# A change to a kernel

A Trainium2 kernel in raw Bass. Each change is traced through the code before it is run; then its result is given, and at the end why.

## The inputs

From the reference program:

~~~python
D_MODEL = 1024
BATCH = 1
SEQ = 256
DEPTH = 2
CHUNK = 64
WINDOW = 128
WIN_CHUNKS = WINDOW // CHUNK
WIN_KEYS = WIN_CHUNKS * CHUNK
ATTN_WIDTH = D_MODEL // 2
POOL_WIDTH = D_MODEL - ATTN_WIDTH
HEAD_DIM = 64
N_Q_HEADS = ATTN_WIDTH // HEAD_DIM
N_KV_HEADS = 2
Q_PER_KV = N_Q_HEADS // N_KV_HEADS
KV_WIDTH = N_KV_HEADS * HEAD_DIM
POOL_WINDOWS = (2, 4, 8, 16)
N_POOL_GROUPS = len(POOL_WINDOWS)
POOL_GROUP_WIDTH = POOL_WIDTH // N_POOL_GROUPS
IN_WIDTH = ATTN_WIDTH + 2 * KV_WIDTH + POOL_WIDTH
D_FF = 2816
N_EXPERTS = 8
TOP_K = 2
N_DENSE = (DEPTH + 1) // 2
N_MOE = DEPTH // 2
RMS_EPS = 1e-6
kernel_name = "hybrid_swa_sink_pool_moe_sandwich"
_drawn_inputs = setup_inputs
def setup_inputs(seed: int = 0) -> dict:
    key = jax.random.key(seed)
    ks = jax.random.split(key, 20)
    f = jnp.float32
    def nrm(k, shape, fan_in):
        return jax.random.normal(k, shape, f) * (fan_in ** -0.5)
    def gain(k, shape):
        return 1.0 + 0.1 * jax.random.normal(k, shape, f)
    return {
        "x": jax.random.normal(ks[0], (BATCH, SEQ, D_MODEL), f),
        "pre_mix_gain": gain(ks[1], (DEPTH, D_MODEL)),
        "w_in": nrm(ks[2], (DEPTH, D_MODEL, IN_WIDTH), D_MODEL),
        "attn_sinks": jax.random.normal(ks[3], (DEPTH, N_Q_HEADS), f),
        "pool_w": nrm(ks[4], (DEPTH, N_POOL_GROUPS, POOL_GROUP_WIDTH, POOL_GROUP_WIDTH), POOL_GROUP_WIDTH),
        "pool_scale": gain(ks[5], (DEPTH, POOL_WIDTH)),
        "attn_out_gain": gain(ks[6], (DEPTH, ATTN_WIDTH)),
        "pool_out_gain": gain(ks[7], (DEPTH, POOL_WIDTH)),
        "w_out": nrm(ks[8], (DEPTH, D_MODEL, D_MODEL), D_MODEL),
        "post_mix_gain": gain(ks[9], (DEPTH, D_MODEL)),
        "pre_ffn_gain": gain(ks[10], (DEPTH, D_MODEL)),
        "post_ffn_gain": gain(ks[11], (DEPTH, D_MODEL)),
        "dense_w_gate": nrm(ks[12], (N_DENSE, D_MODEL, D_FF), D_MODEL),
        "dense_w_up": nrm(ks[13], (N_DENSE, D_MODEL, D_FF), D_MODEL),
        "dense_w_down": nrm(ks[14], (N_DENSE, D_FF, D_MODEL), D_FF),
        "moe_router": nrm(ks[15], (N_MOE, D_MODEL, N_EXPERTS), D_MODEL),
        "moe_w_gate": nrm(ks[16], (N_MOE, N_EXPERTS, D_MODEL, D_FF), D_MODEL),
        "moe_w_up": nrm(ks[17], (N_MOE, N_EXPERTS, D_MODEL, D_FF), D_MODEL),
        "moe_w_down": nrm(ks[18], (N_MOE, N_EXPERTS, D_FF, D_MODEL), D_FF),
    }
def setup_inputs(seed=0):
    import zlib
    import numpy as np
    out = dict(_drawn_inputs(seed))
    spreads = {}
    factors = {}
    for name, (base, spread) in spreads.items():
        noise = np.random.default_rng([zlib.crc32(name.encode()), seed]).standard_normal(out[name].shape)
        drawn = base * np.exp(spread * noise) if base else spread * noise
        out[name] = __import__('jax').numpy.asarray(drawn.astype(out[name].dtype))
    for name, factor in factors.items():
        out[name] = (out[name] * factor).astype(out[name].dtype)
    return out
~~~

## The kernel

This version passes the check below. Parts that the changes do not touch are left out, as marked.

~~~python
from contextlib import ExitStack
import concourse.bass as bass
from concourse import mybir
F32 = mybir.dt.float32
F32R = mybir.dt.float32r
I32 = mybir.dt.int32
ACT = mybir.ActivationFunctionType
ALU = mybir.AluOpType
AX = mybir.AxisListType
P = 128
EPS = 1e-6
CHUNK = 64
HEAD_DIM = 64
N_HEADS = 8
POOL_WINDOWS = (2, 4, 8, 16)
PAD = 16
FAR = 2.0 ** 100
NOT_CHOSEN = -4096.0
PRE_MIX, POOL, ATTN, POST_MIX, PRE_FFN, POST_FFN = range(6)
T_MIX, T_OUT, T_FFN = range(3)
B_GU, B_TP, B_MISC, B_Y = 0, 2, 3, 4
B_HT, B_XG = 6, 7
B_LOGITS, B_PLACES, B_COUNTS, B_ALL, B_XG0 = 4, 4, 7, ((0, 1), (5, 6)), (3, 7)
B_XT = {T_MIX: (2, 4), T_OUT: (4, 6), T_FFN: (4, 6)}
B_KV, B_U, B_Q, B_KT, B_POOLED, B_POOL_OUT = (0, 2), (1, 0), (3, 7), 6, (1, 0), 1
B_WARM, B_GAIN_COLS, B_SCALES = 0, 7, 5
B_SCORES, B_ATTN, B_OUT = (4, 6), (4, 2), (0, 2)
AW = HEAD_DIM + 1
def build_trunk(nc, x, pre_mix_gain, w_in, attn_sinks, pool_w, pool_scale, attn_out_gain, pool_out_gain, w_out,
                post_mix_gain, pre_ffn_gain, post_ffn_gain, dense_w_gate, dense_w_up, dense_w_down, moe_router,
                moe_w_gate, moe_w_up, moe_w_down, out):
    _, S, D = x.shape
    DEPTH = w_in.shape[0]
    E, _, F = moe_w_gate.shape[1:]
    KT = D // P
    TT = S // P
    FC = 256
    NCH = F // FC
    HALF = D // 2
    NG = len(POOL_WINDOWS)
# ... lines 41 to 63 left out
    PIECES = 2 * NCH
    WIDE = 2 * FC
# ... lines 66 to 93 left out
    with ExitStack() as ctx:
        def sb(name, shape, dt=F32, at=ctx):
            return at.enter_context(nc.sbuf_tensor(name, shape, dt))
        def sem(name):
            return ctx.enter_context(nc.semaphore(name))
        lead = sb("lead", [P, 96])
        raw_gu = sb("raw_gu", [P, 2, KT, 2 * FC])
        raw_d = sb("raw_d", [P, 2, 2, D])
        hi_gu = sb("hi_gu", [P, 2, KT, 2 * FC], F32R)
        lo_gu = sb("lo_gu", [P, 2, KT, 2 * FC], F32R)
# ... lines 104 to 118 left out
        ident = sb("ident", [P, P])
        ident_r = sb("ident_r", [P, P], F32R)
# ... lines 121 to 125 left out
        recip_count = sb("recip_count", [P, NG, PAD])
# ... lines 127 to 135 left out
        bias = sb("bias", [P, TT, N_HEADS, P], F32R, at=mix)
        means0 = sb("means0", [P, NG, P], at=mix)
        means1 = sb("means1", [P, NG, P], at=mix)
# ... lines 139 to 142 left out
        u_rows = sb("u_rows", [P, TT, HALF], at=mix)
        pooled_t = sb("pooled_t", [P, TT, NG, P], at=mix)
# ... lines 145 to 151 left out
        means_prev = sb("means_prev", [P, NG, PAD], at=mix)
        v_rows = sb("v_rows", [P, TT, 2, AW], at=mix)
        v_mid = sb("v_mid", [P, 2, AW], at=mix)
        row_max = sb("row_max", [P, TT, N_HEADS], at=mix)
        top = sb("top", [P, TT, N_HEADS], at=mix)
        neg_top = sb("neg_top", [P, TT, N_HEADS], at=mix)
        sink_gap = sb("sink_gap", [P, TT, N_HEADS], at=mix)
        sink_exp = sb("sink_exp", [P, TT, N_HEADS], at=mix)
        denom_all = sb("denom_all", [P, TT, N_HEADS], at=mix)
        inv_denom = sb("inv_denom", [P, TT, N_HEADS], at=mix)
        mix.close()
        probs = (probs0, probs1)
        far = u_rows[:, 0, 0:TT * P].rearrange("p (t s) -> p t s", t=TT)
        slope_row = u_rows[:, 0, TT * P:TT * P + N_HEADS]
        band = u_rows[:, 1, :].rearrange("p (g s) -> p g s", g=NG)
        def scores_at(t, s):
            return ps[:, B_SCORES[t] + s // 4, (s % 4) * P:(s % 4 + 1) * P]
        def in_order(keys, t):
# ... lines 170 to 173 left out
        silu = sb("silu", [P, 2, FC])
        hidden = sb("hidden", [P, 2, FC])
# ... lines 176 to 202 left out
        before = sb("before", [P, P], F32R)
# ... lines 204 to 214 left out
        slot = sb("slot", [P, 2, TT, E + 1])
# ... lines 216 to 238 left out
        ps = ctx.enter_context(nc.psum_tensor("ps", [P, 8, 512], F32))
# ... lines 240 to 257 left out
        gu_loaded = [[sem(f"gu_loaded{b}_{h}") for h in range(2)] for b in range(2)]
# ... lines 259 to 263 left out
        gu_hi_done = sem("gu_hi_done")
        gu_lo_done = sem("gu_lo_done")
        gu_used = sem("gu_used")
        d_hi_done = sem("d_hi_done")
        d_lo_done = sem("d_lo_done")
        d_used = sem("d_used")
# ... lines 270 to 275 stand in the diff
        root_done = sem("root_done")
        rstd_done = sem("rstd_done")
# ... lines 278 to 285 left out
        u_mm = sem("u_mm")
# ... lines 287 to 292 left out
        pooled_mm = sem("pooled_mm")
        pooled_copied = sem("pooled_copied")
# ... lines 295 to 364 left out
        onehot_t_copied = sem("onehot_t_copied")
        scattered = sem("scattered")
        expert_added = sem("expert_added")
        out_stored = sem("out_stored")
# ... lines 369 to 374 stand in the diff
            gain_plan += [(2, l, POST_FFN)] if l == 0 else [(1, l, PRE_FFN), (0, l, POST_FFN)]
        def gain_of(l, n):
            at = next(i for i, g in enumerate(gain_plan) if g[1:] == (l, n))
# ... lines 378 to 380 left out
        def gain_level(s, fill):
            fills = [g for g in gain_plan if g[0] == s][:fill + 1]
# ... lines 383 to 392 left out
        def piece(parity, h, columns=None):
            if columns is None:
                return (slice(None), parity, slice(h * KT // 2, (h + 1) * KT // 2))
            return (slice(None), parity, slice(None), slice(columns, columns + FC))
# ... lines 397 to 402 stand in the diff
            if m < M_U1A:
                return slot, h, (slice(None), slot, slice(None), slice(h * FC, (h + 1) * FC))
            if m < M_OUT0A:
                return slot, h, (slice(None), slot, slice(h * KT // 2, (h + 1) * KT // 2), slice(0, FC))
            return slot, h, (slice(None), slot, slice(h * KT // 2, (h + 1) * KT // 2))
        def mix_count(l, m):
            return 2 * use_mix(l, 0) + m + 1
        block = ctx.enter_context(nc.Block())
        @block.sync
        def _(sp):
            def free_piece(use, h):
                if not (isinstance(use, int) and use < 2):
                    sp.wait_ge(gu_lo_done, use * 2 + (h - 3))
            W_IN_COLUMNS = {M_KV: HALF, M_U0: HALF + 2 * P, M_Q0: 0, M_Q1: FC, M_U1A: HALF + 4 * P, M_U1B: HALF + 4 * P}
            def load_mix(l, m):
                slot, h, _ = mix_piece(l, m)
                base = 2 * use_mix(l, 0)
# ... lines 420 to 429 left out
                if free > 0:
                    sp.wait_ge(gu_lo_done, free)
                k0, kn = (0, KT) if m < M_U1A else (h * KT // 2, KT // 2)
                if m < M_U1A:
                    to, c0, n = slice(h * FC, (h + 1) * FC), W_IN_COLUMNS[m], FC
                elif m < M_OUT0A:
                    to, c0, n = slice(0, FC), W_IN_COLUMNS[m], FC
                else:
                    to, c0, n = slice(0, WIDE), (m - M_OUT0A) // 2 * WIDE, WIDE
# ... lines 439 to 487 left out
            def load_piece(i, q, e, j):
# ... lines 489 to 494 left out
                if j < PIECES - 2:
                    k0, kn, c0 = (j % 4) * 2, 2, (j // 4) * WIDE
                else:
                    k0, kn, c0 = (j - (PIECES - 2)) * KT // 2, KT // 2, F - FC
# ... lines 499 to 558 left out
        def _(pool):
            def load_gain(n):
                s, l, what = gain_plan[n]
                fill = gain_of(l, what)[1]
                if fill:
                    _, lf, former = [g for g in gain_plan[:n] if g[0] == s][-1]
# ... lines 565 to 568 left out
                wide = lambda g: g[l:l + 1, :].broadcast_to([P, g.shape[1]])
# ... lines 570 to 575 left out
                    g = {POST_MIX: post_mix_gain, PRE_FFN: pre_ffn_gain, POST_FFN: post_ffn_gain}[what]
                    pool.dma_start(gains[s][:], wide(g)).then_inc(gain_loaded[s], 16)
            def make_masks():
                pool.iota(far, pattern=[[0, TT], [-1, P]], base=0, channel_multiplier=1,
                          allow_small_or_imprecise_dtypes=True).then_inc(masks_made, 1)
                pool.memset(band[:], 1.0).then_inc(masks_made, 1)
                for g, w in enumerate(POOL_WINDOWS):
                    pool.memset(means_prev[:, g, :], 1.0 / w).then_inc(masks_made, 1)
                for s in range(N_HEADS):
                    h = (s % 4) * 2 + s // 4
                    slope = 2.0 ** (-8.0 * (h + 1) / N_HEADS)
                    pool.memset(slope_row[:, s:s + 1], -slope * HEAD_DIM ** 0.5).then_inc(masks_made, 1)
                pool.wait_ge(masks_made, 2 + NG + N_HEADS)
                pool.affine_select(out=band[:], in_=band[:], compare_op=ALU.is_gt, fill=0.0, base=1,
                                   pattern=[[0, NG], [1, P]], channel_multiplier=-1).then_inc(masks_made, 1)
                pool.memset(far[0:CHUNK, 0, CHUNK:P], FAR).then_inc(masks_made, 1)
                pool.iota(far[0:CHUNK, 1, CHUNK:P], pattern=[[-1, CHUNK]], base=P - CHUNK, channel_multiplier=1,
                          allow_small_or_imprecise_dtypes=True).then_inc(masks_made, 1)
                pool.wait_ge(masks_made, MASKS_FILLED)
                for g, w in enumerate(POOL_WINDOWS):
                    pool.affine_select(out=band[:, g, :], in_=band[:, g, :], compare_op=ALU.is_gt, fill=0.0, base=w,
                                       pattern=[[-1, P]], channel_multiplier=1).then_inc(masks_made, 1)
                    pool.affine_select(out=means_prev[:, g, :], in_=means_prev[:, g, :], compare_op=ALU.is_gt, fill=0.0,
# ... lines 599 to 604 stand in the diff
                pool.tensor_copy(v_mid[0:CHUNK, :, 0:HEAD_DIM], v_rows[0:CHUNK, 1, :, 0:HEAD_DIM]).then_inc(v_mid_ready, 1)
                pool.wait_ge(v_mid_ready, 2 * l + 1)
                pool.tensor_copy(v_mid[CHUNK:P, :, 0:HEAD_DIM], v_rows[CHUNK:P, 0, :, 0:HEAD_DIM]).then_inc(v_mid_ready, 1)
            pool.memset(ident[:], 0.0).then_inc(const_made, 1)
            pool.memset(eps[:], EPS).then_inc(const_made, 1)
            pool.wait_ge(const_made, 2)
            pool.affine_select(out=ident[:], in_=ident[:], compare_op=ALU.not_equal, fill=1.0, base=0,
                               pattern=[[-1, P]], channel_multiplier=1).then_inc(const_made, 1)
# ... lines 613 to 618 stand in the diff
            pool.wait_ge(gu_hi_done, 3)
            for n in (0, 1):
# ... lines 621 to 635 left out
            pool.iota(slot_iota[:], pattern=[[1, P]], base=0, channel_multiplier=0,
                      allow_small_or_imprecise_dtypes=True).then_inc(ffn_const_made, 1)
# ... lines 638 to 640 left out
            pool.iota(tok_iota[:], pattern=[[P, TT], [0, 2]], base=0, channel_multiplier=1,
                      allow_small_or_imprecise_dtypes=True).then_inc(ffn_const_made, 1)
            pool.iota(dest0[:], pattern=[[0, TT], [P, E - 1]], base=1, channel_multiplier=0,
                      allow_small_or_imprecise_dtypes=True).then_inc(ffn_const_made, 1)
            pool.wait_ge(ffn_const_made, 6)
            pool.affine_select(out=before0[:], in_=before0[:], compare_op=ALU.is_gt, fill=0.0, base=0,
                               pattern=[[1, P]], channel_multiplier=-1).then_inc(ffn_const_made, 1)
            pool.affine_select(out=tie[:], in_=tie[:], compare_op=ALU.is_gt, fill=0.0, base=0,
                               pattern=[[1, E], [-1, E]], channel_multiplier=0).then_inc(ffn_const_made, 1)
# ... lines 650 to 678 left out
        def _(act):
# ... lines 680 to 690 left out
            def split_half(m, half):
                slot, h, _ = mix_piece(0, m)
# ... lines 693 to 696 left out
                else:
                    act.wait_ge(gu_loaded[slot][h], 32)
                    act.copy(hi_gu[at], raw_gu[at]).then_inc(gu_hi_done, 1)
            def split_mix(l, m):
                slot, h, at = mix_piece(l, m)
                act.wait_ge(gu_loaded[slot][h], 32 * (use_mix(l, m // 2) // 2 + 1))
                if m in (M_Q0, M_Q1) and l:
                    act.wait_ge(d_used, NCH)
                elif m in (M_U1A, M_U1B):
                    act.wait_ge(kv_mm, TT * (l + 1))
                elif m in (M_OUT0A, M_OUT0B):
                    act.wait_ge(q_mm, 2 * (l + 1))
                elif m in (M_OUT1A, M_OUT1B):
                    act.wait_ge(u_mm, 2 * TT * (l + 1))
                act.copy(hi_gu[at], raw_gu[at]).then_inc(gu_hi_done, 1)
            def split_first(l, j):
# ... lines 713 to 719 left out
                act.copy(hi_gu[at], raw_gu[at]).then_inc(gu_hi_done, 1)
            def norm(idx, src, junk_out, n):
# ... lines 722 to 724 left out
                act.activation(root[:, at], sum_sq[:, at], ACT.Sqrt, scale=1.0 / n,
                               bias=eps[:, 0:1]).then_inc(root_done, 1)
            def norm_by_halves(l, n, t, b, junk_rows=junk_squares, ready=lambda h: None):
# ... lines 728 to 736 left out
                act.activation(sum_sq[:, at], second, ACT.Identity, scale=1.0 / D, bias=eps[:, 0:1]).then_inc(sq_done, 1)
                act.wait_ge(sq_done, idx + 1)
                act.activation(root[:, at], first, ACT.Sqrt, scale=1.0 / D, bias=sum_sq[:, at]).then_inc(root_done, 1)
# ... lines 740 to 756 left out
            def copy_kv(l, t):
                act.wait_ge(kv_mm, TT * l + t + 1)
                r = scale_of(norm_id(l, PRE_MIX, t))
                act.activation(k_rows[:, t, :, :, :], ps[:, B_KV[t], 0:P].rearrange("p (g a d) -> p g a d", g=2, a=1)
                               .broadcast_to([P, 2, 2, HEAD_DIM]), ACT.Copy, scale=r).then_inc(kv_copied, 1)
                act.activation(v_rows[:, t, :, 0:HEAD_DIM], ps[:, B_KV[t], P:2 * P].rearrange("p (g d) -> p g d", g=2),
# ... lines 763 to 774 stand in the diff
                for s in range(N_HEADS):
                    act.activation(probs[t][:, s, :], scores_at(t, s), ACT.Exp,
                                   bias=neg_top[:, t, s:s + 1], scale=HEAD_DIM ** -0.5).then_inc(exp_done, 1)
                act.wait_ge(gap_ready, TT * l + t + 1)
                act.activation(sink_exp[:, t, :], sink_gap[:, t, :], ACT.Exp).then_inc(sink_exp_done, 1)
            def copy_probs(l, t):
                act.wait_ge(probs_turned, TT * l + t + 1)
                act.copy(probs[t][:, 0:4, :], ps[:, B_SCORES[t], :].rearrange("p (h k) -> p h k", h=4)
                         ).then_inc(probs_copied_a, 1)
            def head_norm(l, n, t):
# ... lines 785 to 788 left out
                c0 = HALF if n == POOL else 0
# ... lines 790 to 811 left out
            def mixing(l):
# ... lines 813 to 839 left out
                split_mix(l, M_U1A)
                split_mix(l, M_U1B)
                act.wait_ge(scales_spread, l + 1)
                act.copy(scale_rows[:], ps[:, B_SCALES, 0:S]).then_inc(scales_copied, 1)
                if l == 0:
                    act.copy(gain_cols[:, 2 * KT:3 * KT], ps[:, B_SCALES, S:S + KT]).then_inc(gain_cols_ready, 1)
                act.wait_ge(k_turned, l + 1)
                act.copy(k_t[:], ps[:, B_KT, :].rearrange("p (g s) -> p g s", g=2)).then_inc(k_copied, 1)
                split_mix(l, M_OUT0A)
# ... lines 849 to 864 stand in the diff
                split_mix(l, M_OUT1B)
                transposed(l, T_OUT, 1)
# ... lines 867 to 882 left out
                act.copy(router[:, :, 0, :], router_raw[:]).then_inc(router_hi_done, 1)
# ... lines 884 to 899 left out
            def network():
                def split_d(c, m):
# ... lines 902 to 905 left out
                    for k in range(2):
                        act.copy(hi_d[:, k, :], raw_d[:, c % 2, k, :]).then_inc(d_hi_done, 1)
                def turn(chunk, to=ht_hi):
                    act.wait_ge(h_turned, chunk + 1)
                    act.copy(to[:], ps[:, B_TP, :].rearrange("p (k s) -> p k s", k=2)).then_inc(ht_hi_done, 1)
# ... lines 911 to 1060 left out
            def overflow_experts():
                act.wait_ge(last_lo_done, 2)
                act.copy(spare[:, 2:3], eps[:, 0:1]).then_inc(y_copied, 1)
                with act.Fori(0, E // 2) as i:
                    for q in (E, E + 1):
# ... lines 1066 to 1080 left out
                        act.copy(y_sb[:], banks(B_Y, 2)).then_inc(y_copied, 1)
# ... lines 1082 to 1084 left out
            act.wait_ge(const_made, 4)
# ... lines 1086 to 1100 left out
        def _(pe):
# ... lines 1102 to 1138 left out
            def spread_scales(l):
                if l == 0:
                    pe.wait_ge(ffn_rows_loaded, 16)
                    pe.transpose(ps[:, B_SCALES, S:S + KT], gain_rows[0:KT, 1, :], ident[0:KT, 0:KT])
                pe.wait_ge(rstd_done, norm_id(l, PRE_MIX, TT - 1) + 1)
                for t in range(TT):
# ... lines 1145 to 1153 stand in the diff
                return last
            def cols_times(slot, c0, o):
                for k in range(KT):
                    last = mm3(o, hi_gu[:, slot, k, c0:c0 + P], lo_gu[:, slot, k, c0:c0 + P], xt_hi[:, k, :],
                               xt_lo[:, k, :], k == 0, k == KT - 1)
                return last
            def weights_ready(l, m, k):
                if l == 0 and m in (M_KV, M_U0) and k < KT // 2:
                    pe.wait_ge(first_lo, m + 1)
                else:
                    pe.wait_ge(gu_lo_done, mix_count(l, m))
            def kv(l, t, between=None):
                def ready(k):
                    if between and k == KT // 2:
                        between()
                    raw_ready(l, T_MIX, t, k)
# ... lines 1170 to 1183 stand in the diff
                    last = cols_times(use_mix(l, 1) % 2, n * FC + m * P, ps[:, B_Q[n], m * S:(m + 1) * S])
                last.then_inc(q_mm, 1)
            def turn_keys(l):
                pe.wait_ge(kv_copied, 2 * TT * (l + 1))
                for g in range(2):
                    for t in range(TT):
                        last = pe.transpose(in_order(ps[:, B_KT, g * S:(g + 1) * S], t),
                                            k_rows[:, t, g, :, :].rearrange("p a d -> p (a d)"), ident[:])
# ... lines 1192 to 1196 left out
            def score_products(l, t):
                for m in range(4):
                    for r in range(2):
# ... lines 1200 to 1205 left out
                        for c, own in enumerate((keys[:, CHUNK:3 * CHUNK], in_order(keys, 1))):
                            at = slice(c * CHUNK, (c + 1) * CHUNK)
                            last = pe.matmul(scores_at(t, 4 * r + m)[at], q_t[rows64, m, P + c * CHUNK:P + (c + 1) * CHUNK],
                                             own, start=False, stop=True, skip_group_check=True)
                last.then_inc(scores_mm, 1)
            def turn_probs(l, t):
                pe.wait_ge(exp_done, N_HEADS * (TT * l + t + 1))
                for s in range(N_HEADS):
                    last = pe.transpose(scores_at(t, s), probs[t][:, s, :], ident[:])
                last.then_inc(probs_turned, 1)
            def attend(l, t):
                pe.wait_ge(probs_copied_a, TT * l + t + 1)
                pe.wait_ge(probs_copied_v, TT * l + t + 1)
                if t:
# ... lines 1220 to 1240 stand in the diff
                pe.wait_ge(pool_w_loaded, 16 * (l + 1))
                if t:
                    pe.wait_ge(pool_scaled, TT * l + 1)
                for g in range(NG):
                    last = pe.matmul(ps[:, B_POOL_OUT, g * P:(g + 1) * P], pooled_t[:, t, g, :], pool_w_sb[:, g, :],
                                     start=True, stop=True)
                last.then_inc(pool_mm, 1)
            def out_products(l, t, n, after):
                slot = use_mix(l, W_IN_USES + n) % 2
                a = slice(t * P, (t + 1) * P)
                for k in range(KT):
                    if t == 0 and k % (KT // 2) == 0:
                        pe.wait_ge(gu_lo_done, mix_count(l, M_OUT0A + 2 * n + k // (KT // 2)))
# ... lines 1254 to 1264 left out
            def mixing(l):
                if l == 0:
                    pe.wait_ge(zeros_warm, 1)
                    warm(4)
                    turn_raw(l, T_MIX, 0, turn_gains)
                    warm(4)
# ... lines 1271 to 1276 stand in the diff
                    kv(l, 1)
                q(l, 0)
                spread_scales(l)
                turn_keys(l)
# ... lines 1281 to 1287 stand in the diff
                score_biases(0)
# ... lines 1289 to 1305 stand in the diff
                out_products(l, 0, 1, {0: lambda: turn_rows(l, T_OUT, 1)})
                xt_ready(l, T_OUT, 1)
# ... lines 1308 to 1341 left out
            def all_piece(j, t, between=None):
                hi, lo = flat_piece(hi_gu, piece_slot(0, j)), flat_piece(lo_gu, piece_slot(0, j))
                a = slice(t * P, (t + 1) * P)
                pe.wait_ge(gu_lo_done, piece_of(0, 0, j) + (PIECE0 + 1))
# ... lines 1346 to 1393 left out
            def network():
# ... lines 1395 to 1412 left out
                def turn(chunk):
# ... lines 1414 to 1416 left out
                    for t in range(TT):
                        for k in range(2):
                            c0 = k * TT * P + t * P
# ... lines 1420 to 1642 left out
            pe.wait_ge(const_made, 4)
# ... lines 1644 to 1654 left out
        def _(dve):
            steps = [0]
            def link(ins):
                steps[0] += 1
                ins.then_inc(vec_step, 1)
                dve.wait_ge(vec_step, steps[0])
            def split_gu(use, parity, h, columns=None):
                dve.wait_ge(gu_hi_done, use * 2 + (h + 1))
                at = piece(parity, h, columns)
                dve.tensor_tensor(lo_gu[at], raw_gu[at], hi_gu[at].bitcast(F32), ALU.subtract
                                  ).then_inc(gu_lo_done, 1)
            def split_mix(l, m):
                dve.wait_ge(gu_hi_done, mix_count(l, m))
# ... lines 1668 to 1673 stand in the diff
                if half == 0:
                    dve.wait_ge(first_hi, m + 1)
                else:
                    dve.wait_ge(gu_hi_done, mix_count(0, m))
                dve.tensor_tensor(lo_gu[at], raw_gu[at], hi_gu[at].bitcast(F32), ALU.subtract
                                  ).then_inc(first_lo if half == 0 else gu_lo_done, 1)
# ... lines 1680 to 1698 left out
            def scale_of(idx):
                at = norm_column(idx)
                dve.wait_ge(root_done, idx + 1)
                dve.reciprocal(rstd[:, at], root[:, at]).then_inc(rstd_done, 1)
# ... lines 1703 to 1710 left out
            def pre_norm(l, n, t):
                s, fill = gain_of(l, n)
                r = scale_of(norm_id(l, n, t))
                dve.wait_ge(gain_loaded[s], gain_level(s, fill))
                dve.scalar_tensor_tensor(rows[:, t, :], x_res[:, t, :], r, gains[s][:], ALU.mult, ALU.mult
                                         ).then_inc(rows_ready, 1)
            def weighted_halves(l, n, t, b, to=rows):
                s, fill = gain_of(l, n)
                dve.wait_ge(gain_loaded[s], gain_level(s, fill))
                for h in range(2):
# ... lines 1721 to 1723 left out
                    dve.tensor_tensor(to[:, t, cols], ps[:, b + h, :], gains[s][:, cols], ALU.mult).then_inc(vec_step, 1)
                return steps[0]
            def scaled_sum(l, n, t):
                r = scale_of(norm_id(l, n, t))
                for h in range(2):
                    cols = slice(h * HALF, (h + 1) * HALF)
                    dve.scalar_tensor_tensor(x_res[:, t, cols], rows[:, t, cols], r, x_res[:, t, cols], ALU.mult, ALU.add
# ... lines 1731 to 1735 left out
            def post_norm(l, n, t, src):
                s, fill = gain_of(l, n)
                r = scale_of(norm_id(l, n, t))
# ... lines 1739 to 1762 stand in the diff
                link(dve.tensor_reduce(row_max[:, t, :], banks(B_SCORES[t], 2).rearrange("p (s k) -> p s k", k=P), AX.X,
                                       ALU.max))
                sink = sinks[:, l, :].rearrange("p (m r) -> p r m", r=2)
                by = lambda x: x[:, t, :].rearrange("p (r m) -> p r m", r=2)
                link(dve.scalar_tensor_tensor(by(top), by(row_max), HEAD_DIM ** -0.5, sink, ALU.mult, ALU.max))
                dve.tensor_scalar(neg_top[:, t, :], top[:, t, :], -1.0, None, ALU.mult).then_inc(top_ready, 1)
                dve.tensor_tensor(by(sink_gap), sink, by(top), ALU.subtract).then_inc(gap_ready, 1)
# ... lines 1770 to 1773 left out
            def attention_out(l, t):
                dve.wait_ge(attn_mm, TT * l + t + 1)
                dve.wait_ge(sink_exp_done, TT * l + t + 1)
                mixed = ps[:, B_ATTN[t]:B_ATTN[t] + 2, 0:4 * AW].rearrange("p r (m c) -> p r m c", c=AW)
                by = lambda x: x[:, t, :].rearrange("p (r m) -> p r m", r=2)
                link(dve.tensor_tensor(by(denom_all), mixed[:, :, :, HEAD_DIM], by(sink_exp), ALU.add))
                link(dve.reciprocal(inv_denom[:, t, :], denom_all[:, t, :]))
                dve.tensor_tensor(rows[:, t, 0:HALF].rearrange("p (m r d) -> p m r d", r=2, d=HEAD_DIM),
# ... lines 1782 to 1787 stand in the diff
                dve.wait_ge(pool_mm, TT * l + t + 1)
                dve.tensor_tensor(rows[:, t, HALF:D], ps[:, B_POOL_OUT, :], gains[s][:, 0:HALF], ALU.mult
                                  ).then_inc(pool_scaled, 1)
            def head_norm(l, n, t):
                s, fill = gain_of(l, ATTN)
                dve.wait_ge(gain_loaded[s], gain_level(s, fill))
                c0 = HALF if n == POOL else 0
# ... lines 1795 to 1801 left out
            def mixing(l):
                if l == 0:
# ... lines 1804 to 1810 left out
                    split_half(M_U0, 1)
                    split_mix(l, M_Q0)
# ... lines 1813 to 1819 stand in the diff
                    raw_low(l, T_MIX, 0, 1)
                    post_halves(0, POST_FFN, 1, B_Y + 2)
                    split_mix(l, M_Q0)
# ... lines 1823 to 1826 left out
                    split_mix(l, M_Q1)
                split_mix(l, M_U1A)
                split_mix(l, M_U1B)
                copy_q(l, 0)
# ... lines 1831 to 1847 stand in the diff
                split_mix(l, M_OUT1B)
                low_part(l, T_OUT, 1)
# ... lines 1850 to 1876 left out
            def first_hidden(idx):
                _, t, place = FIRST_HIDDEN[idx]
                dve.wait_ge(silu_done, idx + 1)
                dve.scalar_tensor_tensor(hidden[:, place, :], ps[:, FIRST_BANKS[idx], FC:2 * FC], ffn_scale(t),
                                         silu[:, place, :], ALU.mult, ALU.mult).then_inc(h_done, 1)
            def ffn_scale(t):
                return rstd[:, norm_column(norm_id(0, PRE_FFN, t))]
            def network():
                def split_d(c, chunk, between=None):
                    for k in range(2):
# ... lines 1887 to 1892 left out
                        dve.tensor_tensor(lo, raw_d[:, c % 2, k, :], hi.bitcast(F32), ALU.subtract).then_inc(d_lo_done, 1)
                def turn(chunk, hi=ht_hi, lo=ht_lo):
                    dve.wait_ge(ht_hi_done, chunk + 1)
                    dve.tensor_tensor(lo[:], ps[:, B_TP, :].rearrange("p (k s) -> p k s", k=2),
                                      hi[:].bitcast(F32), ALU.subtract).then_inc(ht_lo_done, 1)
# ... lines 1898 to 1932 left out
            def choose():
# ... lines 1934 to 1938 left out
                own = logits[:].rearrange("p t (e a) -> p t e a", a=1).broadcast_to(pairs)
# ... lines 1940 to 1946 left out
            def find_slots():
# ... lines 1948 to 1960 left out
                for t in range(TT):
                    iota = slot_iota[:].rearrange("p (a s) -> p a s", a=1).broadcast_to([P, E - 1, P])
# ... lines 1963 to 2036 left out
            def gathered_lo(i, q, part):
                e = expert_of(i, q)
                b = B_XG0[part] if isinstance(e, int) and e == 0 else B_XG
                ks = slice(part * 4, (part + 1) * 4)
# ... lines 2041 to 2070 left out
            def experts():
# ... lines 2072 to 2090 left out
                for r in range(2, NCH - 1):
                    period(0, q, r, True, True, last=True)
                    if r in (6, 7):
                        t = r - 6
                        dve.wait_ge(early_scaled, t + 1)
                        dve.scalar_tensor_tensor(acc[:, t, :], rows[:, t, :], back_gate[:, 0, t:t + 1], acc[:, t, :],
                                                 ALU.mult, ALU.add).then_inc(early_summed, 1)
# ... lines 2098 to 2106 left out
                for n in range(2):
                    ks = slice(n * 4, (n + 1) * 4)
                    dve.wait_ge(last_hi_done, n + 1)
                    dve.scalar_tensor_tensor(half_of(xt_lo, 0)[:, ks, :], ps[:, B_Y + n, :].rearrange("p (k s) -> p k s", k=4),
                                             slot_gate[:, 0:1], half_of(xt_hi, 0)[:, ks, :].bitcast(F32), ALU.mult,
                                             ALU.subtract).then_inc(last_lo_done, 1)
# ... lines 2113 to 2118 left out
            def finish(t):
                s, fill = gain_of(1, POST_FFN)
                dve.tensor_tensor(rows[:, t, :], acc[:, t, :], gains[s][:], ALU.mult).then_inc(gained, 1)
# ... lines 2122 to 2124 left out
            def overflow_experts():
# ... lines 2126 to 2129 left out
                with dve.Fori(0, E // 2) as i:
                    for q in (E, E + 1):
# ... lines 2132 to 2137 left out
                        dve.tensor_tensor(half_of(xt_lo, q % 2), banks(B_HT, 2).rearrange("p (k s) -> p k s", k=KT),
                                          half_of(xt_hi, q % 2).bitcast(F32), ALU.subtract).then_inc(over_lo_done, 1)
# ... lines 2140 to 2148 left out
                        for t in range(TT):
                            dve.wait_ge(scattered, e * TT + (t + 1))
                            dve.scalar_tensor_tensor(acc[:, t, :], banks(B_HT, 2), gates[:, t, bass.ds(e, 1)],
                                                     acc[:, t, :], ALU.mult, ALU.add).then_inc(expert_added, 1)
                dve.wait_ge(expert_added, TT * E)
# ... lines 2154 to 2163 stand in the diff
                    network()
            count = experts()
# ... lines 2166 to 2189 left out
~~~

## The check

Each version is built for the chip and then run in the instruction-level simulator with its race detector on. The run must end, and the outputs must be finite and agree with the reference within bounds. A version can fail by a data race, a semaphore race, a deadlock, NaN or inf, wrong values, a read of memory that it has not written, or a refusal by the build. The simulator fills memory that was never written with NaN and refuses most reads of bytes that still belong to an earlier tile. The race detector takes semaphore waits and drains, with what follows from them, as order. Queue order serves between TensorE's matmuls and transposes, except in the row-tile case below; on another engine it does not order a compute instruction's write after an earlier compute instruction's read, whatever the distance. It also counts as data races, when nothing orders them, two engines on one PSUM bank and 32-partition quadrant, reads included; two matmuls from different row tiles of one tiling mode into one bank and quadrant; and two Pool instructions in which different Q7 cores both read or both write the same 16 partitions, the cores being counted from each operand's start partition. A wait on an engine's compute instruction covers its earlier compute instructions. Most reads of SBUF or PSUM bytes last written under another tensor's name are refused, padding included.

## Change 1, to the kernel above

~~~diff
--- before.py
+++ after.py
@@ -270,6 +270,7 @@
         const_made = sem("const_made")
         masks_made = sem("masks_made")
         attn_const_made = sem("attn_const_made")
+        counts_inverted = sem("counts_inverted")
         v_mid_ready = sem("v_mid_ready")
         ffn_const_made = sem("ffn_const_made")
         sq_done = sem("sq_done")
@@ -369,6 +370,7 @@
         FINAL = TT * (2 * DEPTH - 1)
         MASKS_FILLED = 2 + NG + N_HEADS + 3
         MASKS = MASKS_FILLED + 2 * NG
+        ATTN_CONSTS = 9 + NG
         gain_plan = []
         for l in range(DEPTH):
             gain_plan += [(1, l, ATTN), (2, l, POOL), (0, l, POST_MIX)]
@@ -397,6 +399,7 @@
         FIRST_BANKS = (B_GU, B_GU + 1, B_MISC, B_GU + 1)
         FIRST_HIDDEN = [(0, 0, 1), (1, 0, 0), (0, 1, 1), (1, 1, 1)]
         U_ORDER = [(0, 0), (1, 0), (0, 1), (1, 1)]
+        EARLY, LATE = range(KT // 2), range(KT // 2, KT)
         M_KV, M_U0, M_Q0, M_Q1, M_U1A, M_U1B, M_OUT0A, M_OUT0B, M_OUT1A, M_OUT1B = range(2 * MIX_USES)
         def mix_piece(l, m):
             slot, h = use_mix(l, m // 2) % 2, m % 2
@@ -599,6 +602,29 @@
                                        base=w - P, pattern=[[-1, PAD]], channel_multiplier=1).then_inc(masks_made, 1)
                 pool.memset(v_rows[:, :, :, HEAD_DIM:AW], 1.0).then_inc(masks_made, 1)
                 pool.memset(v_mid[:, :, HEAD_DIM:AW], 1.0).then_inc(masks_made, 1)
+            def make_constants():
+                pool.tensor_copy(ident_r[:], ident[:]).then_inc(attn_const_made, 1)
+                pool.wait_ge(masks_made, MASKS + 2)
+                opposite = pooled_t[:, 0].rearrange("p g s -> p (g s)")[:, 0:TT * P].rearrange("p (t s) -> p t s", t=TT)
+                pool.tensor_scalar(opposite, far, -1.0, None, ALU.mult).then_inc(attn_const_made, 1)
+                for g, w in enumerate(POOL_WINDOWS):
+                    pool.tensor_scalar(means1[:, g, :], band[:, g, :], 1.0 / w, None, ALU.mult).then_inc(attn_const_made, 1)
+                pool.wait_ge(attn_const_made, 2 + NG)
+                pool.tensor_tensor(far, far, opposite, ALU.max).then_inc(attn_const_made, 1)
+                own = ident[:].rearrange("p (a s) -> p a s", a=1).broadcast_to([P, NG, P])
+                pool.tensor_tensor(means1[:], means1[:], own, ALU.subtract).then_inc(attn_const_made, 1)
+                pool.wait_ge(attn_const_made, 4 + NG)
+                by_head = slope_row.rearrange("p (s a) -> p s a", a=1).broadcast_to([P, N_HEADS, P])
+                for t in range(TT):
+                    pool.tensor_tensor(bias[:, t, :, :], far[:, t:t + 1, :].broadcast_to([P, N_HEADS, P]), by_head, ALU.mult
+                                       ).then_inc(attn_const_made, 1)
+                pool.tensor_copy(means0[:], means1[:]).then_inc(attn_const_made, 1)
+                pool.wait_ge(attn_const_made, 7 + NG)
+                pool.wait_ge(counts_inverted, 1)
+                pool.tensor_tensor(means0[:, :, 0:PAD], band[:, :, 0:PAD], recip_count[:], ALU.mult).then_inc(attn_const_made, 1)
+                pool.wait_ge(attn_const_made, 8 + NG)
+                own = ident[:, 0:PAD].rearrange("p (a s) -> p a s", a=1).broadcast_to([P, NG, PAD])
+                pool.tensor_tensor(means0[:, :, 0:PAD], means0[:, :, 0:PAD], own, ALU.subtract).then_inc(attn_const_made, 1)
             def gather_values(l):
                 pool.wait_ge(masks_made, MASKS + 2)
                 pool.wait_ge(kv_copied, 2 * TT * (l + 1))
@@ -613,6 +639,7 @@
             pool.iota(recip_count[:], pattern=[[0, NG], [1, PAD]], base=1, channel_multiplier=0,
                       allow_small_or_imprecise_dtypes=True).then_inc(const_made, 1)
             make_masks()
+            make_constants()
             pool.dma_start(sinks[:].rearrange("p l h -> p (l h)"),
                            attn_sinks.rearrange("(a l) h -> a (l h)", a=1).broadcast_to([P, DEPTH * N_HEADS])
                            ).then_inc(sinks_loaded, 16)
@@ -763,12 +790,12 @@
                                ACT.Copy, scale=r).then_inc(kv_copied, 1)
             def copy_u(l, t):
                 act.wait_ge(u_mm, 2 * TT * l + U_ORDER.index((1, t)) + 1)
-                act.wait_ge(attn_const_made, 1)
+                act.wait_ge(attn_const_made, ATTN_CONSTS)
                 act.activation(u_rows[:, t, :], ps[:, B_U[t], :], ACT.Copy, scale=scale_of(norm_id(l, PRE_MIX, t))
                                ).then_inc(u_copied, 1)
-            def copy_pooled(l, t):
-                act.wait_ge(pooled_mm, TT * l + t + 1)
-                act.copy(pooled_t[:, t, :, :], ps[:, B_POOLED[t], :].rearrange("p (g s) -> p g s", g=NG)
+            def copy_pooled_end(l):
+                act.wait_ge(pooled_mm, TT * l + 2)
+                act.copy(pooled_t[:, 1, :, :], ps[:, B_POOLED[1], :].rearrange("p (g s) -> p g s", g=NG)
                          ).then_inc(pooled_copied, 1)
             def softmax(l, t):
                 act.wait_ge(top_ready, TT * l + t + 1)
@@ -849,16 +876,15 @@
                 copy_u(l, 0)
                 split_mix(l, M_OUT0B)
                 softmax(l, 0)
-                copy_pooled(l, 0)
+                softmax(l, 1)
                 copy_probs(l, 0)
-                softmax(l, 1)
-                copy_u(l, 1)
                 act.activation(spare[:, 1:2], eps[:, 0:1], ACT.Sqrt)
                 head_norm(l, POOL, 0)
                 head_norm(l, ATTN, 0)
-                copy_pooled(l, 1)
+                copy_u(l, 1)
                 copy_probs(l, 1)
                 transposed(l, T_OUT, 0)
+                copy_pooled_end(l)
                 split_mix(l, M_OUT1A)
                 head_norm(l, POOL, 1)
                 head_norm(l, ATTN, 1)
@@ -1145,9 +1171,9 @@
                     r = rstd[:, norm_column(norm_id(l, PRE_MIX, t))]
                     last = pe.transpose(ps[:, B_SCALES, t * P:(t + 1) * P], r.broadcast_to([P, P]), ident[:])
                 last.then_inc(scales_spread, 1)
-            def tokens_times(l, slot, c0, t, o, ready):
+            def tokens_times(l, slot, c0, t, o, ready, ks=range(KT)):
                 a = slice(t * P, (t + 1) * P)
-                for k in range(KT):
+                for k in ks:
                     ready(k)
                     last = mm3(o, xt_hi[:, k, a], xt_lo[:, k, a], hi_gu[:, slot, k, c0:c0 + FC],
                                lo_gu[:, slot, k, c0:c0 + FC], k == 0, k == KT - 1)
@@ -1170,14 +1196,17 @@
                     if t == 0 and k % (KT // 2) == 0:
                         weights_ready(l, M_KV, k)
                 tokens_times(l, use_mix(l, 0) % 2, 0, t, ps[:, B_KV[t], 0:FC], ready).then_inc(kv_mm, 1)
-            def u(l, n, t, between=None):
+            def u(l, n, t, between=None, ks=range(KT)):
                 def ready(k):
                     if between and k == KT // 2:
                         between()
                     if (n, t) == (0, 0) and k % (KT // 2) == 0:
                         weights_ready(l, M_U0, k)
                 slot = use_mix(l, 2 * n) % 2
-                tokens_times(l, slot, (FC, 0)[n], t, ps[:, B_U[t], n * FC:(n + 1) * FC], ready).then_inc(u_mm, 1)
+                at = n ^ t
+                last = tokens_times(l, slot, (FC, 0)[n], t, ps[:, B_U[t], at * FC:(at + 1) * FC], ready, ks)
+                if KT - 1 in ks:
+                    last.then_inc(u_mm, 1)
             def q(l, n):
                 pe.wait_ge(gu_lo_done, mix_count(l, (M_Q0, M_Q1)[n]))
                 for m in range(2):
@@ -1220,21 +1249,18 @@
                     pe.wait_ge(v_mid_ready, 2 * (l + 1))
                 for s in range(N_HEADS):
                     o = ps[:, B_ATTN[t] + s // 4, (s % 4) * AW:(s % 4 + 1) * AW]
-                    if t == 0:
-                        last = pe.matmul(o, probs[t][:, s, :], v_rows[:, 0, s % 4 // 2, :], start=True, stop=True)
-                        continue
-                    for c, v in enumerate((v_mid[:, s % 4 // 2, :], v_rows[:, 1, s % 4 // 2, :])):
+                    for c, v in enumerate(((v_rows[:, 0], v_rows[:, 0]), (v_mid[:], v_rows[:, 1]))[t]):
                         at = slice(c * CHUNK, (c + 1) * CHUNK)
-                        last = pe.matmul(o[at], probs[t][:, s, at], v, start=True, stop=True)
+                        last = pe.matmul(o[at], probs[t][:, s, at], v[:, s % 4 // 2, :], start=True, stop=True)
                 last.then_inc(attn_mm, 1)
             def pool_means(l, t):
                 pe.wait_ge(u_copied, TT * l + t + 1)
                 for g in range(NG):
-                    c = slice(g * P, (g + 1) * P)
-                    o = ps[:, B_POOLED[t], c]
-                    last = pe.matmul(o, u_rows[:, t, c], (means0, means1)[t][:, g, :], start=True, stop=t == 0)
+                    own, former = (slice(n * P, (n + 1) * P) for n in (g ^ 2 * t, g))
+                    o = ps[:, B_POOLED[t], g * P:(g + 1) * P]
+                    last = pe.matmul(o, u_rows[:, t, own], (means0, means1)[t][:, g, :], start=True, stop=t == 0)
                     if t:
-                        last = pe.matmul(o[:, 0:PAD], u_rows[:, 0, c], means_prev[:, g, :], start=False, stop=True)
+                        last = pe.matmul(o[:, 0:PAD], u_rows[:, 0, former], means_prev[:, g, :], start=False, stop=True)
                 last.then_inc(pooled_mm, 1)
             def pool_products(l, t):
                 pe.wait_ge(pooled_copied, TT * l + t + 1)
@@ -1271,6 +1297,7 @@
                     kv(l, 0, lambda: turn_raw(l, T_MIX, 1))
                     kv(l, 1)
                     u(l, 0, 0)
+                    u(l, 0, 1, ks=EARLY)
                 else:
                     kv(l, 0)
                     u(l, 0, 0, lambda: turn_raw(l, T_MIX, 1))
@@ -1281,7 +1308,7 @@
                 q(l, 1)
                 pe.wait_ge(gu_lo_done, mix_count(l, M_U1B))
                 u(l, 1, 0)
-                pe.wait_ge(attn_const_made, 1)
+                pe.wait_ge(attn_const_made, ATTN_CONSTS)
                 pe.wait_ge(masks_made, MASKS + 2)
                 pe.wait_ge(k_copied, l + 1)
                 pe.wait_ge(q_copied, 2 * (l + 1))
@@ -1289,17 +1316,17 @@
                 score_biases(1)
                 score_products(l, 0)
                 score_products(l, 1)
-                u(l, 0, 1)
+                u(l, 0, 1, ks=LATE if l == 0 else range(KT))
                 pool_means(l, 0)
                 turn_probs(l, 0)
                 pool_products(l, 0)
+                attend(l, 0)
                 u(l, 1, 1)
-                attend(l, 0)
-                pool_means(l, 1)
                 turn_probs(l, 1)
                 turn_rows(l, T_OUT, 0)
+                pool_means(l, 1)
+                attend(l, 1)
                 pool_products(l, 1)
-                attend(l, 1)
                 xt_ready(l, T_OUT, 0)
                 out_products(l, 0, 0, {})
                 pe.wait_ge(pool_scaled, TT * (l + 1))
@@ -1668,6 +1695,13 @@
                 at = mix_piece(l, m)[2]
                 dve.tensor_tensor(lo_gu[at], raw_gu[at], hi_gu[at].bitcast(F32), ALU.subtract
                                   ).then_inc(gu_lo_done, 1)
+            def split_half_of(l, m, half):
+                dve.wait_ge(gu_hi_done, mix_count(l, m))
+                slot, h, _ = mix_piece(l, m)
+                at = (slice(None), slot, slice(h * KT // 2 + 2 * half, h * KT // 2 + 2 * half + 2))
+                split = dve.tensor_tensor(lo_gu[at], raw_gu[at], hi_gu[at].bitcast(F32), ALU.subtract)
+                if half:
+                    split.then_inc(gu_lo_done, 1)
             def split_half(m, half):
                 slot, h, _ = mix_piece(0, m)
                 at = (slice(None), slot, slice(half * KT // 2, (half + 1) * KT // 2), slice(h * FC, (h + 1) * FC))
@@ -1739,24 +1773,10 @@
                 dve.wait_ge(gain_loaded[s], gain_level(s, fill))
                 link(dve.scalar_tensor_tensor(rows[:, t, :], src, r, gains[s][:], ALU.mult, ALU.mult))
                 dve.tensor_tensor(x_res[:, t, :], x_res[:, t, :], rows[:, t, :], ALU.add).then_inc(x_updated, 1)
-            def make_constants():
-                link(dve.tensor_scalar(recip_count[:, 0, :], recip_count[:, 0, :], float(POOL_WINDOWS[0]), None, ALU.min))
-                for g, w in enumerate(POOL_WINDOWS[1:], 1):
+            def invert_counts():
+                for g, w in enumerate(POOL_WINDOWS):
                     link(dve.tensor_scalar(recip_count[:, g, :], recip_count[:, g, :], float(w), None, ALU.min))
-                link(dve.reciprocal(recip_count[:], recip_count[:]))
-                dve.tensor_copy(ident_r[:], ident[:])
-                dve.wait_ge(masks_made, MASKS)
-                link(dve.scalar_tensor_tensor(far, far, -1.0, far, ALU.mult, ALU.max))
-                by_head = slope_row.rearrange("p (s a) -> p s a", a=1).broadcast_to([P, N_HEADS, P])
-                for t in range(TT):
-                    dve.tensor_tensor(bias[:, t, :, :], far[:, t:t + 1, :].broadcast_to([P, N_HEADS, P]), by_head, ALU.mult)
-                for g, w in enumerate(POOL_WINDOWS):
-                    link(dve.scalar_tensor_tensor(means1[:, g, :], band[:, g, :], 1.0 / w, ident[:], ALU.mult, ALU.subtract))
-                link(dve.tensor_copy(means0[:], means1[:]))
-                own = ident[:, 0:PAD].rearrange("p (a s) -> p a s", a=1).broadcast_to([P, NG, PAD])
-                link(dve.tensor_tensor(means0[:, :, 0:PAD], band[:, :, 0:PAD], recip_count[:], ALU.mult))
-                dve.tensor_tensor(means0[:, :, 0:PAD], means0[:, :, 0:PAD], own, ALU.subtract
-                                  ).then_inc(attn_const_made, 1)
+                dve.reciprocal(recip_count[:], recip_count[:]).then_inc(counts_inverted, 1)
             def attention_max(l, t):
                 dve.wait_ge(scores_mm, TT * l + t + 1)
                 dve.wait_ge(sinks_loaded, 16)
@@ -1782,6 +1802,10 @@
                                   mixed[:, :, :, 0:HEAD_DIM].rearrange("p r m d -> p m r d"),
                                   inv_denom[:, t, :].rearrange("p (r m a) -> p m r a", r=2, a=1)
                                   .broadcast_to([P, 4, 2, HEAD_DIM]), ALU.mult).then_inc(attn_scaled, 1)
+            def copy_pooled_start(l):
+                dve.wait_ge(pooled_mm, TT * l + 1)
+                dve.tensor_copy(pooled_t[:, 0, :, :], ps[:, B_POOLED[0], :].rearrange("p (g s) -> p g s", g=NG)
+                                ).then_inc(pooled_copied, 1)
             def pool_out(l, t):
                 s, fill = gain_of(l, POOL)
                 dve.wait_ge(gain_loaded[s], gain_level(s, fill))
@@ -1813,7 +1837,6 @@
                     scale_of(norm_id(l, PRE_MIX, 0))
                     scale_of(norm_id(l, PRE_MIX, 1))
                     split_mix(l, M_Q1)
-                    make_constants()
                 else:
                     post_halves(0, POST_FFN, 0, B_Y)
                     raw_low(l, T_MIX, 0, 0)
@@ -1831,17 +1854,19 @@
                 copy_q(l, 1)
                 split_mix(l, M_OUT0A)
                 attention_max(l, 0)
-                split_mix(l, M_OUT0B)
                 attention_max(l, 1)
+                split_half_of(l, M_OUT0B, 0)
+                copy_pooled_start(l)
                 copy_probs(l, 0)
                 pool_out(l, 0)
                 attention_out(l, 0)
                 head_norm(l, POOL, 0)
                 head_norm(l, ATTN, 0)
+                split_half_of(l, M_OUT0B, 1)
                 copy_probs(l, 1)
                 low_part(l, T_OUT, 0)
+                attention_out(l, 1)
                 pool_out(l, 1)
-                attention_out(l, 1)
                 split_mix(l, M_OUT1A)
                 head_norm(l, POOL, 1)
                 head_norm(l, ATTN, 1)
@@ -2154,10 +2179,11 @@
                 for t in range(TT):
                     finish(t)
             dve.memset(hi_gu[:, 1, KT - 1, :].bitcast(F32), 0.0).then_inc(zeros_warm, 1)
+            dve.wait_ge(const_made, 4)
+            invert_counts()
             dve.wait_ge(gain_cols_turned, 1)
             dve.tensor_copy(gain_cols[:, 0:2 * KT], ps[:, B_GAIN_COLS, 0:2 * KT]).then_inc(gain_cols_ready, 1)
             dve.wait_ge(gain_cols_ready, 1)
-            dve.wait_ge(const_made, 4)
             for l in range(DEPTH):
                 mixing(l)
                 if l == 0:
~~~

### Trace

1. The hunks in order.
 - New semaphore `counts_inverted`, `ATTN_CONSTS = 9 + NG` = 13, and ranges `EARLY` = 0..3, `LATE` = 4..7.
 - Pool gains `make_constants`, writing `ident_r`, `means0/1` and `bias`, with scratch in `pooled_t`.
 - ACT: `copy_u` waits for 13, `copy_pooled_end` handles only t=1, and the mixing order changes.
 - PE: `tokens_times`/`u` take `ks`. Column place becomes `n ^ t` in `B_U`. `attend` splits t=0 into 64-row outputs, and `pool_means` uses `g ^ 2 * t`.
 - PE order: `u(l, 0, 1, ks=EARLY)` is added for l=0, the LATE half stays at the old place, and the attend/pool order moves.
 - DVE: `split_half_of`, `invert_counts` and `copy_pooled_start` arrive, `make_constants` leaves, and the order changes.

2. Pool constant counts. `ident_r` gives 1, `opposite` 2, four `means1` 6; the wait is 2+NG=6. The max and the subtract give 8; the wait is 8. Two `bias` and one `means0` copy give 11; the wait is 7+NG=11. The product gives 12 and is awaited; the subtract gives 13 = `ATTN_CONSTS`. Every dependent Pool operation has a wait between it and its producer.

3. Does the removed DVE chain leave a reader uncovered? PE waits for 13 before `score_biases(0)`, and ACT waits for 13 before overwriting `u_rows`, where `far` and `band` live. `opposite` fills 256 of the 512 words of `pooled_t[:, 0]`; its reader is the max, inside those 13. The DVE write there waits for `pooled_mm`, which follows `u_copied` and so the 13. The Pool operands are all SBUF, so its lack of PSUM access is respected.

4. `recip_count`: DVE waits `const_made` 4 (two memsets, the select, the iota), each clamp is linked, and the reciprocal increments `counts_inverted`. Pool waits for 1 before reading. DVE needs nothing from Pool after `const_made` for this, so no cycle arises.

5. Column layout of u. For t=0, n=0 goes to 0:256 and n=1 to 256:512 of bank 1. For t=1, n=0 goes to 256:512 and n=1 to 0:256 of bank 0. `own` = g^2 at t=1 gives 2,3,0,1, which selects the swapped columns; `former` = g reads t=0 unswapped. The values agree.

6. Does the split accumulation of u(0,1) survive? EARLY does k=0 with start, then k=1..3; LATE does k=4..7 without start. Between them PE writes q into banks 3 and 7, scales into 5, keys into 6, u(1,0) into bank 1, and scores into 4..7. No start hits bank 0, so its written-bits stay. `u(l, 1, 1)` starts in bank 0 only after LATE has finished. At l=0 `u_mm` is incremented only where 7 is in `ks`, so its count stays 4 per layer.

7. Who else uses bank 0 while EARLY runs? `B_KV` = (0, 2) and `B_U` = (1, 0). `kv(l, 0)` writes bank 0 columns 0:256, and ACT's `copy_kv(l, 0)` reads `ps[:, B_KV[t], 0:P]` and `P:2 * P`, on all 128 partitions. EARLY writes `ps[:, 0, 256:512]`. The columns are disjoint but the bank and quadrants are the same. The Trainium skill's PSUM page says a TensorE write and a ScalarE read in one bank and quadrant collide even at disjoint columns.

8. Does a wait order EARLY after `copy_kv(0, 0)`? The PE sequence at l=0 is `kv(l, 0, ...)`, `kv(l, 1)`, `u(l, 0, 0)`, `u(l, 0, 1, ks=EARLY)`. In `u`, `ready` waits only where `(n, t) == (0, 0)`, so EARLY has no wait of its own. The first `pe.wait_ge(kv_copied, ...)` is in `turn_keys`, after `q(l, 0)` and `spread_scales`. In the old order u(0,1) came after that wait, which protected bank 0.

9. Could an earlier PE wait cover it through another engine? The last is u(0,0)'s late half: `weights_ready` waits `gu_lo_done` at `mix_count(0, M_U0)` = 2. That increment comes from DVE `split_half(M_U0, 1)`. DVE then does `split_mix(l, M_Q0)`, and only after it `scale_of(norm_id(l, PRE_MIX, 0))`, which raises `rstd_done`. `copy_kv` takes that rstd as `scale=r`, so it can run correctly only after that DVE point. ACT's `scale_of` and its order in lines 813 to 839 are left out. If its copy were ahead of the split that PE needs, ACT would wait for an rstd which DVE produces only after that split, and that would hang. The kv raw waits are part of producing the kv sum and cannot imply that bank 0 has been read.

10. Concretely: with `gu_lo_done` at 2, PE finishes u(0,0) in bank 1 and proceeds into four k steps in bank 0. Meanwhile DVE splits Q0, computes rstd, and ACT reads bank 0 twice. Nothing connects those reads to EARLY in either direction. The suspicion holds at l=0; l=1 keeps the whole u(0,1) behind `turn_keys`.

11. `attend` at t=0: each half contracts over all 128 rows, output rows 0:64 and 64:128. These share one row tile with different column tiles, and each has start and stop, so no row-tile conflict and no lost sum. `v[:, s % 4 // 2, :]` has shape [P, 65] in all four cases.

12. Reordered waits. ACT `copy_u(l, 1)` needs `u_mm` 4; PE gets there after `attend(l, 0)`, which needs only the copies of probs 0 that are issued earlier. `pool_means(l, 1)` needs `u_copied` 2, issued before `transposed`. `pool_products(l, 1)` needs `pooled_copied` 2, which ACT gives after `transposed(l, T_OUT, 0)`, whose rows PE turned before. No cycle appears in the printed lines.

13. `split_half_of(l, M_OUT0B, 0)` increments nothing; half 1 increments `gu_lo_done` later on the same DVE queue. A wait on that instruction covers the earlier half, and no other `gu_lo_done` increment lies between.

14. Weighing: the constants, column swap, partial accumulation and wait order close. Bank 0 between PE's EARLY matmuls and ACT's `copy_kv(0, 0)` is left unordered, early in layer 0, and the dependency on rstd makes an overlooked ordering unlikely. The forecast is a data race on a PSUM bank, met before any result is compared.

Verdict before the run: it fails with a data race (chance of passing: 5 in 100).

### Result

The version was refused by the build.

~~~text
AssertionError: tensor_tensor on nc.gpsimd: max with in0 dt.float32, in1 dt.float32 and out dt.float32 has no Pool-engine datapath: with a floating-point out the Pool engine runs only pow, or add, subtract and mult on floating-point inputs (neuron-cc: NCC_IBIR766 "the Pool engine only supports pow/add/subtract/mult for float TensorTensor", or NCC_IXCG966 / NCC_IXCG083 when in0 is a 32- or 64-bit integer); use nc.vector.tensor_tensor
  line 2213, in kernel: build_trunk(nc, *args, out)
  line 561, in build_trunk: @block.gpsimd
  line 642, in _: make_constants()
  line 613, in make_constants: pool.tensor_tensor(far, far, opposite, ALU.max).then_inc(attn_const_made, 1)
~~~

## Trying a fix

The message refuses `pool.tensor_tensor(far, far, opposite, ALU.max)`: with a float32 output Pool's `tensor_tensor` has only pow, add, subtract and mult. The change moved `far`'s absolute value from DVE's `scalar_tensor_tensor` to Pool. Steps 2 and 3 checked counts and memories, not the operation. The other Pool `tensor_tensor` calls use subtract or mult. The repair returns this one operation to DVE after `MASKS`, signals it through `counts_inverted`, and has Pool wait for 2 before `bias`. Without `opposite` and the max, the Pool counts become 1, then 1+NG, 2+NG, 5+NG, 6+NG and 7+NG. Steps 7 to 10 also name an unordered bank: EARLY writes bank 0 while ACT's `copy_kv(0, 0)` may read it. A PE wait for both copies of t=0, `kv_copied` at 2, orders that too.

~~~diff
--- before.py
+++ after.py
@@ -371,5 +371,5 @@
         MASKS_FILLED = 2 + NG + N_HEADS + 3
         MASKS = MASKS_FILLED + 2 * NG
-        ATTN_CONSTS = 9 + NG
+        ATTN_CONSTS = 7 + NG
         gain_plan = []
         for l in range(DEPTH):
@@ -606,13 +606,11 @@
                 pool.tensor_copy(ident_r[:], ident[:]).then_inc(attn_const_made, 1)
                 pool.wait_ge(masks_made, MASKS + 2)
-                opposite = pooled_t[:, 0].rearrange("p g s -> p (g s)")[:, 0:TT * P].rearrange("p (t s) -> p t s", t=TT)
-                pool.tensor_scalar(opposite, far, -1.0, None, ALU.mult).then_inc(attn_const_made, 1)
                 for g, w in enumerate(POOL_WINDOWS):
                     pool.tensor_scalar(means1[:, g, :], band[:, g, :], 1.0 / w, None, ALU.mult).then_inc(attn_const_made, 1)
-                pool.wait_ge(attn_const_made, 2 + NG)
-                pool.tensor_tensor(far, far, opposite, ALU.max).then_inc(attn_const_made, 1)
+                pool.wait_ge(attn_const_made, 1 + NG)
                 own = ident[:].rearrange("p (a s) -> p a s", a=1).broadcast_to([P, NG, P])
                 pool.tensor_tensor(means1[:], means1[:], own, ALU.subtract).then_inc(attn_const_made, 1)
-                pool.wait_ge(attn_const_made, 4 + NG)
+                pool.wait_ge(attn_const_made, 2 + NG)
+                pool.wait_ge(counts_inverted, 2)
                 by_head = slope_row.rearrange("p (s a) -> p s a", a=1).broadcast_to([P, N_HEADS, P])
                 for t in range(TT):
@@ -620,8 +618,7 @@
                                        ).then_inc(attn_const_made, 1)
                 pool.tensor_copy(means0[:], means1[:]).then_inc(attn_const_made, 1)
-                pool.wait_ge(attn_const_made, 7 + NG)
-                pool.wait_ge(counts_inverted, 1)
+                pool.wait_ge(attn_const_made, 5 + NG)
                 pool.tensor_tensor(means0[:, :, 0:PAD], band[:, :, 0:PAD], recip_count[:], ALU.mult).then_inc(attn_const_made, 1)
-                pool.wait_ge(attn_const_made, 8 + NG)
+                pool.wait_ge(attn_const_made, 6 + NG)
                 own = ident[:, 0:PAD].rearrange("p (a s) -> p a s", a=1).broadcast_to([P, NG, PAD])
                 pool.tensor_tensor(means0[:, :, 0:PAD], means0[:, :, 0:PAD], own, ALU.subtract).then_inc(attn_const_made, 1)
@@ -1298,4 +1295,5 @@
                     kv(l, 1)
                     u(l, 0, 0)
+                    pe.wait_ge(kv_copied, 2)
                     u(l, 0, 1, ks=EARLY)
                 else:
@@ -1778,4 +1776,6 @@
                     link(dve.tensor_scalar(recip_count[:, g, :], recip_count[:, g, :], float(w), None, ALU.min))
                 dve.reciprocal(recip_count[:], recip_count[:]).then_inc(counts_inverted, 1)
+                dve.wait_ge(masks_made, MASKS)
+                dve.scalar_tensor_tensor(far, far, -1.0, far, ALU.mult, ALU.max).then_inc(counts_inverted, 1)
             def attention_max(l, t):
                 dve.wait_ge(scores_mm, TT * l + t + 1)
~~~

Pool keeps only multiplies, subtracts and copies; DVE needs only Pool's masks, so no cycle forms. `ATTN_CONSTS` falls to 11, and every Pool wait matches its new count. PE's added wait should be met once DVE publishes the rstd, provided ACT's left-out order copies t=0 first and needs no later PE work. Another build restriction on the Pool operations or a hidden race in the reordered mixing remains possible, but a pass is more likely. Chance of passing: 72 in 100.

The patched version passed the check.

The pass confirms that the absolute value on DVE removes the refusal and that the new counts hold; nothing was run on a chip. The patch cures it, and gives up Pool's share of that operation and EARLY's overlap with `copy_kv(0, 0)`. No run tested the `kv_copied` wait alone, which rests on ACT's left-out order. "DVE needs only Pool's masks" is false: it also waits for `const_made` at 4. Pool raises both before its wait for `counts_inverted`, so there is still no cycle between the two.

## Why change 1 failed

The message supplies the deciding rule: with a floating-point output, Pool's `tensor_tensor` runs only pow, or add, subtract and mult on floating-point inputs. Before the change, `link(dve.scalar_tensor_tensor(far, far, -1.0, far, ALU.mult, ALU.max))` kept the maximum on the Vector engine, where the build accepts it.

On a chip. The build refuses this version, so no program exists and nothing reaches a chip.

The trace in hindsight. Step 2 counted the max as one increment, and step 3 checked the order around its buffers and that its operands lie in SBUF. Neither asked whether Pool has that operation on float32. Step 14 then closed the constants and forecast a data race, so the verdict named failure but not the fault that the build reports. The engine, the operation and the buffers were all printed, and `sb` defaults to `F32`. The Trainium skill's "GPSIMD Engine Reference" lists elementwise max among the work for which VectorE is the better choice; that is a preference, so the message's rule had to be known.

Steps 7 to 10 named a second hazard: the EARLY matmuls in bank 0 against ACT's reads of the kv result there. The build stopped first, so no run shows that race, and the printed lines of the failing version have no PE wait between the two. The patched version adds `pe.wait_ge(kv_copied, 2)` before EARLY. Its pass agrees with steps 7 to 10 but does not prove them, because no version was run with EARLY in bank 0 and without that wait.

To carry over. When elementwise work moves from `dve` to `pool`, check each operation with its dtypes against what Pool accepts, before counting semaphores. A float32 `tensor_tensor` with `ALU.max` is refused there.
